# A change to a kernel

A Trainium2 kernel in raw Bass. Each change is traced through the code before it is run; then its result is given, and at the end why.

## The inputs

From the reference program:

~~~python
D_MODEL = 1024
BATCH = 1
SEQ = 512
DEPTH = 1
PLE_DIM = 256
NSA_HEADS = 8
NSA_GROUPS = 2
NSA_HPG = NSA_HEADS // NSA_GROUPS
HEAD_DIM = 64
CMP_LEN = 32
CMP_STRIDE = 16
CMP_HIDDEN = 256
SEL_LEN = 64
SEL_TOP = 16
WINDOW = 512
Q_BLOCK = 128
FORCE_SCORE = 1e4
CONV_CH = 512
CONV_WIDTH = 31
D_FF = 2816
FFN_CONV_WIDTH = 3
EPS = 1e-6
NEG = -1e30
NSA_Q = NSA_HEADS * HEAD_DIM
NSA_KV = 3 * 2 * NSA_GROUPS * HEAD_DIM
NSA_GATE = 3 * NSA_HEADS
CONV_IN = 2 * CONV_CH
MERGE = 2 * D_MODEL
N_IN = NSA_Q + NSA_KV + NSA_GATE + CONV_IN + MERGE
IN_SPLITS = (NSA_Q, NSA_Q + NSA_KV, NSA_Q + NSA_KV + NSA_GATE, NSA_Q + NSA_KV + NSA_GATE + CONV_IN)
DEPTH_2 = 2
N_MIXERS = 2
N_HEADS = 16
HEAD_DIM_2 = D_MODEL // N_HEADS
CONV_WIDTH_2 = 3
D_FF_2 = 4 * D_MODEL
N_ATTN = (DEPTH_2 + 1) // 2
N_CONV = DEPTH_2 // 2
RMS_EPS = 1e-6
NEG_INF = -1e30
_drawn_inputs = setup_inputs
def setup_inputs(seed=0):
    out = dict(first_inputs(seed))
    for name, value in second_inputs(seed + 1).items():
        if name != "x":
            out[name + "_2"] = value
    return out
def setup_inputs(seed=0):
    import zlib
    import numpy as np
    out = dict(_drawn_inputs(seed))
    spreads = {}
    factors = {'cmp_pos_k': 64.0,
     'cmp_pos_v': 8.0,
     'conv_b': 2.876,
     'conv_ln_b': 5.488,
     'b_conv_out': 3.117,
     'ffn_conv_b': 2.696,
     'g_ple': 5.619}
    for name, (base, spread) in spreads.items():
        noise = np.random.default_rng([zlib.crc32(name.encode()), seed]).standard_normal(out[name].shape)
        drawn = base * np.exp(spread * noise) if base else spread * noise
        out[name] = __import__('jax').numpy.asarray(drawn.astype(out[name].dtype))
    for name, factor in factors.items():
        out[name] = (out[name] * factor).astype(out[name].dtype)
    return out
~~~

## The kernel

This version passes the check below. Parts that the changes do not touch are left out, as marked.

~~~python
import math
from contextlib import ExitStack
import numpy as np
import concourse.bass as bass
from concourse import mybir
P = 128
S = 512
D = 1024
DC = D // P
HD = 64
NEG = -1e30
EPS = 1e-6
# ... lines 13 to 24 left out
QB = S // P
# ... lines 26 to 89 left out
def bank_table():
    U = layout_units()
    bank = {}
# ... lines 93 to 95 left out
        bank[glu_unit(t)] = (4, 5, 6, 0, 1, 2, 3, 0)[t]
    for n in range(4):
        bank[kv_unit(n)] = (1, 2, 3, 0)[n]
    bank[U["q0"]], bank[U["gates"]] = 2, 0
    for u in range(U["pairs"], U["mix"]):
        bank[u] = u % 2
# ... lines 102 to 109 left out
    bank.update(zip(range(U["forget"], U["fox"] + 3), (2, 4, 5, 6)))
    for u in range(U["fox"] + 3, U["fox_out"]):
        bank[u] = u % 2
    bank[U["fox"] + 5] = NB
# ... lines 114 to 118 left out
    before, holder = {}, {}
    for u in sorted(bank):
        before[u] = holder.get(bank[u])
# ... lines 122 to 136 left out
def slot_table(groups):
    done, passed = {}, 0
    for u in range(layout_units()["end"]):
        done[u] = ("unit_done", u + 1)
    for u0 in sorted(groups):
        for j in range(groups[u0] - 1):
            passed += 1
            done[u0 + j] = ("group_used", passed)
    return done
# ... lines 146 to 153 left out
def build(nc, x_in, p_in, weights, vectors, last_gain, out):
    U = layout_units()
    GROUPS = group_sizes()
    BANK, BANK_BEFORE = bank_table()
    SLOT_DONE = slot_table(GROUPS)
    with ExitStack() as ctx:
        def sb(name, shape, dt=F32, scope=ctx):
            tile = scope.enter_context(nc.sbuf_tensor(name, shape, dt))
            rest = -(-(-math.prod(shape[1:]) // 8) * 8) % LINE
            if rest:
                scope.enter_context(nc.sbuf_tensor(name + "_rest", [P, rest], F32))
            return tile
# ... lines 166 to 186 left out
        ones = sb("ones", [P, P])
        ones_r = sb("ones_r", [P, P], F32R)
# ... lines 189 to 193 left out
        head_sel = sb("head_sel", [P, 8])
# ... lines 195 to 244 left out
            p_raw = sb("p_raw", [P, 2, S], scope=ff)
            p_hi = sb("p_hi", [P, 2, S], F32R, ff)
            p_lo = sb("p_lo", [P, 2, S], F32R, ff)
        with ExitStack() as pl:
            E = sb("ple_e", [P, DC, S], scope=pl)
# ... lines 250 to 259 stand in the diff
            fprob = sb("fprob", [P, 2, 1280], scope=fx)
            fstat = sb("fstat", [P, 3, 2, QB], scope=fx)
            fpt_hi = sb("fpt_hi", [P, 2, S], F32R, fx)
            fpt_lo = sb("fpt_lo", [P, 2, S], F32R, fx)
            with ExitStack() as early:
                logf = sb("logf", [P, 4, S], scope=early)
            fo_hi = sb("fo_hi", [P, DC, S], F32R, fx)
# ... lines 267 to 273 stand in the diff
            c3t = sb("c3t", [P, 5, S], scope=c3)
        ps = ctx.enter_context(nc.psum_tensor("ps", [P, 8, S], F32))
        w_loaded = [sem(f"w_loaded{s}") for s in range(RAW)]
        w_hi_ready = sem("w_hi_ready")
        w_ready = sem("w_ready")
        unit_done = sem("unit_done")
        group_used = sem("group_used")
        bank_free = sem("bank_free")
# ... lines 282 to 292 left out
        def stage_sems(stage, *names):
            return {n: sem(f"{stage}_{n}") for n in names}
        s_glu = stage_sems("glu", "t", "sig", "pad")
        s_cmp = stage_sems("cmp", "dup", "blk", "hi", "lo", "gelu", "turned", "ghi", "glo", "out", "khi", "klo")
        s_kv = stage_sems("kv", "hi", "lo", "turned", "zero")
        s_gate = stage_sems("gate", "sig", "turned", "ready")
        s_mrg = stage_sems("merge", "sig", "conv")
        s_ln = stage_sems("ln", "sum", "mean", "cent", "sq", "acc", "var", "sd", "inv", "bc", "n", "act", "hi", "lo")
        s_mix = stage_sems("mix", "a", "b", "hi", "lo")
# ... lines 302 to 308 stand in the diff
        s_ple = stage_sems("ple", "phi", "plo", "epe", "e", "t", "sig", "g")
        s_c3 = stage_sems("c3", "t", "zz", "z2", "tap", "y", "hi")
        s_fin = stage_sems("last", "z", "sq", "bias", "root", "inv", "turned", "g", "out")
        last_gain_loaded = sem("last_gain_loaded")
        def vcol(name, i, n=1):
            return vec[:, ds(i + VEC[name], n)]
        def norm2_col(layer, which, i):
            return vec[:, ds(i + (VEC["norm2"] + (layer * 6 + which) * DC), 1)]
# ... lines 317 to 320 left out
        TURN_BANKS = [BANK[U["ple2"] + 2 + i] for i in (1, 2, 3)] + [NB] + [BANK[U["ple2"] + 6 + i] for i in range(4)]
# ... lines 322 to 352 left out
        def _(pool):
# ... lines 354 to 357 left out
            pool.memset(head_sel[:], 0.0).then_inc(c_pool, 1)
            pool.memset(own[:], 1.0).then_inc(c_pool, 1)
            pool.wait_ge(c_pool, 6)
            pool.affine_select(out=ident[:], in_=ident[:], compare_op=ALU.not_equal, fill=1.0, base=0,
                               pattern=[[-1, P]], channel_multiplier=1).then_inc(c_pool, 1)
            pool.affine_select(out=causal[:], in_=causal[:], compare_op=ALU.is_ge, fill=NEG, base=0,
                               pattern=[[-1, P]], channel_multiplier=1).then_inc(c_pool, 1)
            pool.affine_select(out=cmask[:], in_=cmask[:], compare_op=ALU.is_ge, fill=NEG, base=-31,
# ... lines 366 to 372 stand in the diff
                                   pattern=[[-2, 8]], channel_multiplier=1).then_inc(c_pool, 1)
            for g in range(2):
                cols = own[:, g * HD:(g + 1) * HD]
                pool.affine_select(out=cols, in_=cols, compare_op=ALU.is_ge, fill=0.0, base=(NC1 - 1, -NC1)[g],
                                   pattern=[[0, HD]], channel_multiplier=(-1, 1)[g]).then_inc(c_pool, 1)
            pool.wait_ge(c_pool, 16)
            def low(u):
                slot = u % RING
                pool.wait_ge(w_hi_ready, u + 1)
                pool.tensor_tensor(w_lo[:, slot, :], w_raw[:, u % RAW, :], w_hi[:, slot, :].bitcast(F32),
                                   ALU.subtract).then_inc(w_ready, 1)
# ... lines 384 to 389 left out
            for half in range(2):
                cols = slice(half * UW // 2, (half + 1) * UW // 2)
                pool.wait_ge(first_hi if half == 0 else w_hi_ready, 1)
                pool.tensor_tensor(w_lo[:, 0, cols], w_raw[:, 0, cols], w_hi[:, 0, cols].bitcast(F32),
                                   ALU.subtract).then_inc(first_ready if half == 0 else w_ready, 1)
            u = 1
            for n, u0, embed in ((5, U["forget"], False), (7, U["mlp1_up0"], False), (9, U["ple1"] + 2, True),
                                 (11, U["conv3"], False), (13, U["mlp2_up0"], False), (15, U["ple2"] + 2, True)):
                while u < u0 + (2 if embed else 3):
                    low(u)
                    u += 1
                add_squares(n, 1, 3)
                if embed:
                    low(u)
                    u += 1
                add_squares(n, 3, 4)
                low(u)
                add_squares(n, 4, 6)
                low(u + 1)
                add_squares(n, 6, DC)
                u += 2
            while u < U["end"]:
                low(u)
                u += 1
            pool.wait_ge(last_gain_loaded, 16)
            for t in range(DC):
                pool.wait_ge(bank_free, U["ple2"] + 2 + t + 1)
                pool.tensor_tensor(E[:, t, :], M[:, t, :], G[:, t // 4 * S:(t // 4 + 1) * S], ALU.mult).then_inc(s_fin["g"], 1)
        @block.tensor
        def _(pe):
# ... lines 420 to 427 left out
            def bank_here(u):
                if BANK_BEFORE[u] is not None:
                    pe.wait_ge(bank_free, BANK_BEFORE[u] + 1)
            def part(u, k0, k1, xh=xg_hi, xl=xg_lo, n=DC, ready=None):
# ... lines 432 to 434 left out
                for k in range(k0, k1):
# ... lines 436 to 438 left out
                    mm = three(ps[:, BANK[u], :], wh, xh[:, k, :], wl, xl[:, k, :], k == 0, k == n - 1)
# ... lines 440 to 443 left out
            def group(u0, k0, k1, xh=xg_hi, xl=xg_lo, ready=None, tiles=None):
                size = GROUPS[u0]
                for k in range(k0, k1):
                    if ready is not None:
                        ready(k)
                    for t in range(*(tiles or (0, size))):
# ... lines 450 to 452 left out
                        elif pos == (DC // 2 if u == 0 else 0):
# ... lines 454 to 457 left out
                        mm = three(ps[:, BANK[u0 + t], :], wh, xh[:, k, :], wl, xl[:, k, :], k == 0, k == DC - 1)
                        if k == DC - 1:
                            mm.then_inc(unit_done, 1)
                        elif pos == DC - 1:
                            mm.then_inc(group_used, 1)
            def group_begin(u0, prep, tile_here=None):
# ... lines 464 to 466 left out
                for t in range(size):
# ... lines 468 to 471 left out
                    pe.matmul(ps[:, BANK[u0 + t], :], wh, xg_hi[:, 0, :], start=True, stop=False)
                    pe.matmul(ps[:, BANK[u0 + t], :], wl, xg_hi[:, 0, :], start=False, stop=False)
                pe.wait_ge(prep_lo, DC * prep + 1)
                for t in range(size):
                    pe.matmul(ps[:, BANK[u0 + t], :], wblock(u0, t)[0], xg_lo[:, 0, :], start=False, stop=False)
# ... lines 477 to 496 left out
            def norm_spread(n):
                pe.wait_ge(inv_done, n)
                for tb in range(QB):
                    mm = pe.matmul(ps[:, NB, tb * P:(tb + 1) * P], rms_c[:, 1, tb:tb + 1].to_broadcast([P, P]), ident[:],
# ... lines 501 to 511 left out
            for _ in range(EARLY_IDLE):
                pe.matmul(ps[:, 0, 0:P], ones[:], ones[:], start=True, stop=True)
# ... lines 514 to 539 left out
            def values_turn(j):
                pe.wait_ge(bank_free, kv_unit(2 + j) + 1)
# ... lines 542 to 577 left out
            def head_scores(A, s, qi, terms):
                if s:
                    pe.wait_ge(A["exps"], 2 * s)
                n = (qi + 1) * P
                qs = slice(qi * P, n)
                for t, (a, b) in enumerate(terms):
                    for hd in range(2):
                        rows = slice(hd * HD, (hd + 1) * HD)
# ... lines 586 to 610 left out
            def cmp_scores(p):
                pe.wait_ge(bank_free, query_unit(p) + 1)
                if p:
                    pe.wait_ge(A1["exps"], 16 * p)
                for hd in range(2):
                    pe.matmul(ps[:, 2 + hd, 0:P], ident_r[:], cmp_mask_r[:].rearrange("p a b -> p (a b)"), start=True, stop=False)
                for qi in range(QB):
                    qs = slice(qi * P, (qi + 1) * P)
                    for t, (q, k) in enumerate(((q_hi, kc_hi), (q_hi, kc_lo), (q_lo, kc_hi))):
                        for hd in range(2):
                            rows = slice(hd * HD, (hd + 1) * HD)
# ... lines 622 to 635 left out
            def scores(j, qi):
                p, br, par = j // 2, j % 2, j // 2 % 2
# ... lines 638 to 655 left out
            for j in range(9):
                b = j - 1
                for i in range(QB):
# ... lines 659 to 668 left out
                    if j == 8 and i == 0:
                        pe.wait_ge(s_ln["sum"], 3)
                        pe.wait_ge(A1["exps"], 64)
                        pe.matmul(ps[:, 2, :], mean_ch[:], ln_sum[:], start=True, stop=True).then_inc(s_ln["mean"], 1)
                    if b >= 0:
                        if i:
                            values(b, i - 1)
                        elif b:
# ... lines 677 to 693 left out
            for tb in range(QB):
                mm = pe.matmul(ps[:, 3, tb * P:(tb + 1) * P], rms_c[:, 1, tb:tb + 1].to_broadcast([P, P]), ident[:], start=True, stop=True)
            mm.then_inc(s_ln["bc"], 1)
            pe.wait_ge(A1["olo"], 4)
            def mix_nsa(u):
                weights_here(u)
                bank_here(u)
                for k in range(4):
                    wh, wl = wblock(u, k)
                    three(ps[:, BANK[u], :], wh, o_hi[:, k, :], wl, o_lo[:, k, :], k == 0, k == 3)
            def mix_conv(u):
                for k in range(4):
                    wh, wl = wblock(u, 4 + k)
                    mm = three(ps[:, MIX_CONV[BANK[u]], :], wh, xg_hi[:, k, :], wl, xg_lo[:, k, :], k == 0, k == 3)
# ... lines 708 to 723 left out
            for kind, p in ffn_order(len(FF1_PARTS)):
# ... lines 725 to 733 left out
                elif kind == "up":
                    for u in range(u0, u0 + 2 * FF1_PARTS[p]):
                        unit(u)
                else:
                    hidden0 = U[f"ffn_up{p}"]
                    def hidden_here(k, hidden0=hidden0):
                        pe.wait_ge(bank_free, hidden0 + 2 * k + 2)
                    for u in range(u0, u0 + DC):
                        unit(u, h_hi[:, p % 2], h_lo[:, p % 2], FF1_PARTS[p], hidden_here if u == u0 else None)
            def embed_tiles(n, t0, t1):
                for t in range(t0, t1):
# ... lines 745 to 751 left out
                    for k in range(2):
                        if n < 2:
                            wh, wl = wblock(uu, 2 * m + k)
                            mm = three(ps[:, BANK[u], :], wh, p_hi[:, k, :], wl, p_lo[:, k, :], k == 0, k == 1)
                        else:
                            wh, wl = (w[:, uu % RING, k * S:(k + 1) * S] for w in (w_hi, w_lo))
                            ph, pl_ = (x[:, k, m * P:(m + 1) * P] for x in (p_hi, p_lo))
                            mm = three(ps[:, BANK[u], :], ph, wh, pl_, wl, k == 0, k == 1)
# ... lines 760 to 773 left out
            def idle(u0, n):
                for _ in range(n):
                    pe.matmul(ps[:, BANK[u0], :], ident_r[:], ident_r[:].unsqueeze(1).to_broadcast([P, QB, P]), start=True, stop=True)
# ... lines 777 to 787 left out
            u0 = U["fox"]
# ... lines 789 to 793 left out
                made[0] += n
            def fox_here(k):
                pe.wait_ge(A2["olo"], CREDIT + 2 * k + 2)
            def fill_out(k):
                group(U["fox_out"], k, k + 1, fo_hi, fo_lo, fox_here)
            pe.wait_ge(r_done, copies(5))
# ... lines 800 to 815 stand in the diff
                    pe.wait_ge(A2["lo"], CREDIT + 8 * p)
                    for tb in range(QB):
                        mm = pe.transpose(ps[:, 4, tb * P:(tb + 1) * P], fv[:, 0, tb * P:(tb + 1) * P], ident[:])
                    mm.then_inc(A2["vturned"], 1)
                def turn(hd, kb):
                    e = 8 * p + 4 * hd + kb
                    pe.wait_ge(A2["lo"], e + 1)
                    if kb == 0:
                        pe.wait_ge(A2["probs"], CREDIT + 8 * p + 7 + hd)
# ... lines 825 to 827 left out
                    mm.then_inc(A2["turned"], 1)
                def pv(hd, kb):
                    pe.wait_ge(A2["lo"], 8 * p + 4 * hd + kb + 1 + CREDIT)
                    o = ps[:, 6 + hd, kb * P:S]
                    ph, pl = (t[:, kb % 2, kb * P:S] for t in (fpt_hi, fpt_lo))
                    pe.matmul(o, fv_hi[:, kb, :], ph, start=kb == 0, stop=False)
                    pe.matmul(o, fv_hi[:, kb, :], pl, start=False, stop=False)
                    pe.matmul(o, fv_lo[:, kb, :], ph, start=False, stop=kb == QB - 1).then_inc(A2["pv"], 1)
                def more(i):
                    if p < 7:
                        fill(FOX_FILL[p][i])
# ... lines 839 to 845 stand in the diff
                scores(3); more(3)
                pe.wait_ge(A2["vlo"], p + 1)
                pe.wait_ge(A2["olo"], p * 2 + 1)
                turn(0, 0); turn(0, 1); more(4); pv(0, 0); turn(0, 2); more(5); pv(0, 1); turn(0, 3); more(6); pv(0, 2)
                turn(1, 0); pv(0, 3); turn(1, 1); more(7)
                pe.wait_ge(A2["olo"], p * 2 + 2)
                if p == 0:
                    pe.wait_ge(bank_free, u0 + 6)
# ... lines 854 to 861 left out
            def mlp(n, norm_n, prep):
                for kind, p in ffn_order(len(FF2_PARTS)):
# ... lines 864 to 868 left out
                    elif kind == "up":
                        for u in range(u0, u0 + DC):
                            unit(u)
                    else:
                        hidden0 = U[f"mlp{n}_up{p}"]
                        def hidden_here(k, hidden0=hidden0):
                            pe.wait_ge(bank_free, hidden0 + k + 1)
# ... lines 876 to 897 left out
            def gated_here(k):
                pe.wait_ge(bank_free, U["conv3"] + 3 * k + 3)
# ... lines 900 to 912 left out
            for h in range(2):
                for j in range(4):
# ... lines 915 to 917 left out
                    for kk, tb in (cells if h == 0 else sorted(cells, key=lambda c: c[1])):
# ... lines 919 to 927 left out
                        mm = three(ps[:, BANK[acc], :], xh, wh, xl, wl, k == 0, k == DC - 1)
                        if kk == 1 and tb == QB - 1:
                            mm.then_inc(unit_done, 1)
                        elif k == DC - 1:
# ... lines 932 to 934 left out
            for n in range(DC):
                tb, h = divmod(n, 2)
                if tb >= 2:
                    pe.wait_ge(bank_free, u0 + (6, 8)[tb - 2])
# ... lines 939 to 944 left out
        def _(dve):
            def scaled(u, out, done=bank_free):
                dve.wait_ge(unit_done, u + 1)
                dve.tensor_tensor(out, ps[:, BANK[u]:BANK[u] + 1, :], R[:], ALU.mult).then_inc(done, 1)
            def bank(u):
                return ps[:, BANK[u]:BANK[u] + 1, :]
            def low(out, x, hi, done):
                dve.tensor_tensor(out, x, hi.bitcast(F32), ALU.subtract).then_inc(done, 1)
# ... lines 953 to 964 left out
            def prep_low(prep, m, g):
                dve.wait_ge(prep_hi, DC * prep + m + 1)
                dve.scalar_tensor_tensor(xg_lo[:, m:m + 1, :], X[:, m:m + 1, :], g, xg_hi[:, m:m + 1, :].bitcast(F32),
                                         ALU.mult, ALU.subtract).then_inc(prep_lo, 1)
            dve.memset(ones[:], 1.0).then_inc(c_dve, 1)
# ... lines 970 to 972 left out
            for n, key in enumerate(("exps", "lo", "olo", "probs")):
                dve.memset(token[:, n + 1:n + 2], 0.0).then_inc(A2[key], CREDIT)
            dve.memset(token[:, 9:10], 0.0).then_inc(s_mrg["sig"], CREDIT)
            dve.wait_ge(c_dve, 1)
            for t in (vv_hi, vv_lo):
                for hd in range(2):
                    other = t[:, hd, :, :, (1 - hd) * HD:(2 - hd) * HD].rearrange("p a b c -> p (a b) c")
                    dve.tensor_scalar(other, ones[:, 0:HD].unsqueeze(1).to_broadcast([P, 2 * QB, HD]), 0.0, None,
# ... lines 981 to 1005 left out
            def glu_tile(i):
# ... lines 1007 to 1011 left out
                dve.tensor_tensor(glu[:, i:i + 1, PAD:PAD + S], T[:, i % 2:i % 2 + 1, :], bank(v), ALU.mult).then_inc(bank_free, 2 if i < 2 else 4)
            def blocks(kv, pos):
                for g in range(2):
                    src = kv_dup[:, 2 * kv + g, :].rearrange("p (c s) -> p s c", s=16)
                    for half in range(2):
                        o = blk[:, kv, 8 * half:8 * half + 8, g * NC1:(g + 1) * NC1]
                        at = VEC[pos] + 8 * half
                        dve.tensor_tensor(o, src[:, 0:16:2, half:half + NC1],
                                          vec[:, at:at + 8].unsqueeze(2).to_broadcast([P, 8, NC1]), ALU.add).then_inc(s_cmp["blk"], 1)
# ... lines 1021 to 1027 left out
            def kv_scaled(n, out):
                dve.wait_ge(unit_done, kv_unit(n) + 1)
                dve.tensor_tensor(out, bank(kv_unit(n)), R[:], ALU.mult).then_inc(bank_free, 2)
# ... lines 1031 to 1041 left out
            for j in range(4):
                uu = U["cmp_in"] + j
                dve.wait_ge(unit_done, uu + 1)
                dve.tensor_tensor(kv_dup[0:HD, j, :], ps[0:HD, BANK[uu], :], R[0:HD, 0, :], ALU.mult).then_inc(s_cmp["dup"], 1)
                dve.tensor_tensor(kv_dup[HD:P, j, 0:S - 1], ps[HD:P, BANK[uu], 1:S], R[HD:P, 0, 1:S], ALU.mult).then_inc(bank_free, 1)
            dve.memset(kc_f[:], 0.0).then_inc(s_cmp["out"], 1)
            dve.wait_ge(s_cmp["dup"], 4)
            dve.wait_ge(bank_free, U["cmp_in"] + 4)
# ... lines 1050 to 1053 left out
            dve.wait_ge(bank_free, glu_unit(1) + 1)
# ... lines 1055 to 1060 left out
            dve.wait_ge(bank_free, glu_unit(5) + 1)
# ... lines 1062 to 1068 left out
            dve.wait_ge(bank_free, kv_unit(1) + 1)
# ... lines 1070 to 1076 left out
            def query_low(p):
                dve.wait_ge(A1["qhi"], p + 1)
                dve.scalar_tensor_tensor(q_lo[:, p % 2:p % 2 + 1, :], bank(query_unit(p)), HD ** -0.5,
                                         q_hi[:, p % 2:p % 2 + 1, :].bitcast(F32), ALU.mult, ALU.subtract).then_inc(bank_free, 1)
# ... lines 1081 to 1087 left out
            dve.tensor_copy(kc_f[0:HD, 0:NC1], ps[0:HD, 4, 0:NC1]).then_inc(s_cmp["out"], 1)
            dve.tensor_copy(kc_f[HD:P, 0:NC1], ps[HD:P, 4, NC1:2 * NC1]).then_inc(s_cmp["out"], 1)
            dve.tensor_tensor(vc_f[:], ps[0:2 * NC1, 5, 0:P], own[:], ALU.mult).then_inc(s_cmp["out"], 1)
            dve.memset(token[:, 12:13], 0.0).then_inc(bank_free, 1)
# ... lines 1092 to 1097 left out
            def peak(A, e, par, st, qi, b):
                dve.wait_ge(A["scores"], e + 1)
                dve.tensor_reduce(st[:, 0, par, qi:qi + 1], ps[:, b, 0:(qi + 1) * P], AX.X, ALU.max, negate=True).then_inc(A["peak"], 1)
            def normalise(A, e, i, par, st, pr, qi, gate=None):
                dve.wait_ge(A["exps"], e + 1 + CREDIT)
                dve.wait_ge(A["probs"], i + CREDIT)
                dve.reciprocal(st[:, 2, par, qi:qi + 1], st[:, 1, par, qi:qi + 1]).then_inc(A["inv"], 1)
# ... lines 1105 to 1114 left out
            def head_normalise(A, s, qi, st, probs, gate=None):
                dve.wait_ge(A["exps"], 2 * s + 2)
# ... lines 1117 to 1140 left out
            def cmp_peak(p):
# ... lines 1142 to 1147 left out
                dve.tensor_tensor(prob_heads[p % 2], sc, c_stat[:, 0].unsqueeze(3).to_broadcast([P, 2, QB, NC1]),
                                  ALU.subtract).then_inc(s_cs["sub"], 1)
# ... lines 1150 to 1185 left out
            for j in range(9):
                p, br, b = j // 2, j % 2, j - 1
                for i in range(QB):
# ... lines 1189 to 1204 left out
                    if b >= 0:
                        if i == 0 and b % 2:
                            cmp_low(b // 2)
                        elif i == 0 and b:
# ... lines 1209 to 1216 left out
                    if j == 8 and i == 0:
                        dve.wait_ge(s_ln["mean"], 1)
                        for ct in range(CT):
                            dve.tensor_tensor(acc4[ct], acc4[ct], ps[:, 2, :], ALU.subtract).then_inc(s_ln["cent"], 1)
                    elif j == 8 and i < 3:
# ... lines 1222 to 1229 left out
            for ct in range(CT):
# ... lines 1231 to 1233 left out
                if ct >= 1:
                    dve.wait_ge(s_ln["hi"], ct)
                    low(xg_lo[:, ct - 1, :], acc4[ct - 1], xg_hi[:, ct - 1, :], s_ln["lo"])
            dve.wait_ge(s_ln["hi"], CT)
            low(xg_lo[:, CT - 1, :], acc4[CT - 1], xg_hi[:, CT - 1, :], s_ln["lo"])
            def mix(m, sigmoids):
# ... lines 1240 to 1243 left out
                conv = ps[:, MIX_CONV[BANK[u]]:MIX_CONV[BANK[u]] + 1, :]
# ... lines 1245 to 1247 left out
                dve.tensor_tensor(T[:, j:j + 1, :], T[:, j:j + 1, :], conv, ALU.add).then_inc(bank_free, 1)
                dve.wait_ge(s_mix["hi"], m + 1)
                low(y_lo[:, m:m + 1, :], T[:, j:j + 1, :], y_hi[:, m:m + 1, :], s_mix["lo"])
            for m in range(DC):
                mix(m, 2 if m < 4 else 4)
            def add_to(dst, m, u):
                dve.wait_ge(unit_done, u + 1)
                dve.tensor_tensor(dst[:, m:m + 1, :], dst[:, m:m + 1, :], bank(u), ALU.add).then_inc(bank_free, 1)
            def copy_to(dst, m, u):
                dve.wait_ge(unit_done, u + 1)
                dve.tensor_copy(dst[:, m:m + 1, :], bank(u)).then_inc(bank_free, 1)
# ... lines 1259 to 1265 left out
            def skip_embedding(n):
                dve.memset(token[:, 10 + n:11 + n], 0.0).then_inc(bank_free, 2)
            def p_low(n):
                dve.wait_ge(s_ple["phi"], n + 1)
                low(p_lo[:], p_raw[:], p_hi[:], s_ple["plo"])
# ... lines 1271 to 1273 left out
            for kind, p in ffn_order(len(FF1_PARTS)):
                u0 = U[f"ffn_{kind}{p}"]
                base = sum(FF1_PARTS[:p])
                if kind == "up":
                    for m in range(FF1_PARTS[p]):
                        tile, done = base + m, 2 * (base + m)
                        gate, val = bank(u0 + 2 * m), bank(u0 + 2 * m + 1)
                        for j, t in enumerate((gate, val)):
                            scaled(u0 + 2 * m + j, t, s_ffn["t"])
                            y = u4[:, j:j + 1, :]
                            dve.wait_ge(s_ffn["t2"], done + j + 1)
                            dve.scalar_tensor_tensor(y[:, :, 1:S], t[:, :, 0:S - 1], vcol("ffn_w", tile + 22 * j + 44), y[:, :, 1:S],
                                                     ALU.mult, ALU.add).then_inc(s_ffn["tap"], 1)
                            dve.wait_ge(s_ffn["tap"], done + j + 1)
                            dve.scalar_tensor_tensor(y[:, :, 2:S], t[:, :, 0:S - 2], vcol("ffn_w", tile + 22 * j), y[:, :, 2:S],
                                                     ALU.mult, ALU.add).then_inc(s_ffn["conv"], 1)
                        dve.wait_ge(s_ffn["gelu"], base + m + 1)
                        dve.wait_ge(s_ffn["conv"], done + 2)
                        dve.tensor_tensor(gate, gate, u4[:, 1:2, :], ALU.mult).then_inc(s_ffn["h"], 1)
                        dve.wait_ge(s_ffn["hhi"], base + m + 1)
                        dve.tensor_tensor(h_lo[:, p % 2, m:m + 1, :], gate, h_hi[:, p % 2, m:m + 1, :].bitcast(F32),
                                          ALU.subtract).then_inc(bank_free, 2)
                elif p < len(FF1_PARTS) - 1:
# ... lines 1297 to 1302 left out
            def ple_gate(n, norm_n, dst):
# ... lines 1304 to 1312 left out
                for m in range(DC):
# ... lines 1314 to 1316 left out
                    elif m and m >= at_once:
# ... lines 1318 to 1325 left out
                    else:
                        dve.tensor_tensor(M[:, m:m + 1, :], E[:, m:m + 1, :], t, ALU.mult).then_inc(bank_free, 1)
# ... lines 1328 to 1343 left out
            u0 = U["fox"]
            def fox_scaled(n):
                if n % 3 < 2:
                    scaled(u0 + n, bank(u0 + n), A2["qk"])
                else:
                    scaled(u0 + n, fv[:])
# ... lines 1350 to 1361 stand in the diff
            dve.tensor_tensor(f0, ps[:, BANK[uu], :], R[:, 0, :], ALU.mult).then_inc(bank_free, 1)
            fox_scaled(0)
            fox_scaled(1)
            dve.memset(f3, 1.0).then_inc(s_fg["dve"], 1)
            dve.wait_ge(bank_free, uu + 1)
            dve.tensor_scalar(f1, f0, vec[:, VEC["b_forget"]:VEC["b_forget"] + 1], 0.0, ALU.add, ALU.min).then_inc(s_fg["dve"], 1)
# ... lines 1368 to 1372 left out
            dve.tensor_tensor(f0, f2, f1, ALU.subtract).then_inc(s_fg["dve"], 1)
            dve.wait_ge(s_fg["dve"], 3)
            dve.tensor_tensor_scan(c_rows[:], f3, f0, 0.0, ALU.mult, ALU.add).then_inc(s_fg["dve"], 1)
            dve.wait_ge(s_fg["act"], 4)
            dve.wait_ge(s_fg["dve"], 4)
            for first in (32, 96):
                rows = slice(first, first + 32)
# ... lines 1380 to 1386 stand in the diff
                if p == 7:
                    return
                while counted[1] < counted[0]:
                    fox_low(counted[1])
                    counted[1] += 1
                ended = 5 if (p, i) == (0, 0) else fox_made(p, i) // DC
# ... lines 1393 to 1395 left out
            def fox_pair(p):
                e0 = 8 * p
                def mx(qi):
                    for hd in range(2):
                        peak(A2, e0 + 2 * qi + hd, hd, fstat, qi, 2 + hd)
                def nrm(qi):
                    for hd in range(2):
                        e = e0 + 2 * qi + hd
                        normalise(A2, e, e, hd, fstat, fprob[:, hd, :], qi)
                def lo(hd, kb):
                    split_turned(A2, e0 + 4 * hd + kb, kb % 2, (fpt_hi, fpt_lo), kb)
                def out_low(hd):
                    rows = slice(hd * HD, (hd + 1) * HD)
                    dve.wait_ge(A2["ohi"], 2 * p + hd + 1)
                    low(fo_lo[rows, p:p + 1, :], ps[rows, 6 + hd:7 + hd, :], fo_hi[rows, p:p + 1, :], A2["olo"])
# ... lines 1411 to 1414 left out
                dve.wait_ge(A2["vhi"], p + 1)
                low(fv_lo[:], ps[:, 4, :].rearrange("p (a b) -> p a b", b=P), fv_hi[:], A2["vlo"])
# ... lines 1417 to 1439 left out
            def post(k, n, layer, which, after, prep=None):
                norm_inverse(n)
                dve.wait_ge(bcast_done, n)
                def branch(m):
                    dve.scalar_tensor_tensor(after[m % 2], M[:, m:m + 1, :], norm2_col(layer, which, m), ps[:, NB:NB + 1, :],
# ... lines 1445 to 1462 left out
            def mlp(k):
                for kind, p in ffn_order(len(FF2_PARTS)):
                    u0 = U[f"mlp{k + 1}_{kind}{p}"]
                    if kind == "up":
                        for m in range(DC):
# ... lines 1468 to 1472 left out
                            low(h_lo[:, p % 2, m:m + 1, :], t, h_hi[:, p % 2, m:m + 1, :], bank_free)
                    elif p == 0:
# ... lines 1475 to 1477 left out
                    elif p < len(FF2_PARTS) - 1:
# ... lines 1479 to 1490 left out
            for m in range(DC):
# ... lines 1492 to 1507 left out
                dve.tensor_tensor(cy_lo[:, m:m + 1, :], b, cy_hi[:, m:m + 1, :].bitcast(F32), ALU.subtract).then_inc(bank_free, 3)
# ... lines 1509 to 1514 left out
            def gated(t):
                dve.wait_ge(s_ple["sig"], 2 * DC + t + 1)
                dve.tensor_tensor(M[:, t:t + 1, :], E[:, t:t + 1, :], bank(u0 + t), ALU.mult).then_inc(bank_free, 1)
# ... lines 1518 to 1542 left out
        def _(act):
            def copy_hi(out, x, done, scale=1.0):
                act.activation(out, x, ACT.Copy, scale=scale).then_inc(done, 1)
# ... lines 1546 to 1554 left out
            def bank(u):
                return ps[:, BANK[u]:BANK[u] + 1, :]
            def taken(u):
                act.wait_ge(bank_free, u + 1)
# ... lines 1559 to 1600 left out
            act.activation(ones_r[:], ones[:], ACT.Copy).then_inc(c_act, 1)
# ... lines 1602 to 1665 left out
            def exps(A, e, par, st, pr, qi, b):
                act.wait_ge(A["peak"], e + 1)
                act.activation(pr[:, P_OFF[qi]:P_OFF[qi] + (qi + 1) * P], ps[:, b, 0:(qi + 1) * P], ACT.Exp,
                               bias=st[:, 0, par, qi:qi + 1], accum_out=st[:, 1, par, qi:qi + 1]).then_inc(A["exps"], 1)
# ... lines 1670 to 1672 left out
            def head_exps(A, s, qi, st, probs):
                act.wait_ge(A["peak"], s + 1)
                for hd in range(2):
                    act.activation(probs[:, hd, P_OFF[qi]:P_OFF[qi] + (qi + 1) * P], ps[:, 2 + hd, 0:(qi + 1) * P], ACT.Exp,
                                   bias=st[:, 0, hd, qi:qi + 1], accum_out=st[:, 1, hd, qi:qi + 1]).then_inc(A["exps"], 1)
# ... lines 1678 to 1703 left out
            for j in range(9):
                p, br, b = j // 2, j % 2, j - 1
                for i in range(QB):
# ... lines 1707 to 1711 left out
                    if b >= 0:
                        if i == 0 and b % 2:
                            cmp_high(b // 2)
                        elif i == 0 and b:
# ... lines 1716 to 1725 left out
                    elif j == 8 and i == 2:
# ... lines 1727 to 1733 left out
            for ct in range(CT):
# ... lines 1735 to 1737 left out
                copy_hi(xg_hi[:, ct, :], conv_acc[:, ct, :], s_ln["hi"])
# ... lines 1739 to 1741 left out
            def mix(m):
                taken(U["mix"] + m)
                copy_hi(y_hi[:, m:m + 1, :], T[:, m % 2:m % 2 + 1, :], s_mix["hi"])
# ... lines 1745 to 1754 left out
            def p_high(n):
                act.wait_ge(p_loaded, 16 * (n + 1))
                copy_hi(p_hi[:], p_raw[:], s_ple["phi"])
# ... lines 1758 to 1765 left out
            for kind, p in ffn_order(len(FF1_PARTS)):
                u0 = U[f"ffn_{kind}{p}"]
                base = sum(FF1_PARTS[:p])
                if kind == "up":
                    for m in range(FF1_PARTS[p]):
                        first = (7, 8, 9)
                        ahead = first[m] if p == 0 and m < len(first) else 2 * m + 2 + RING
                        gate = bank(u0 + 2 * m)
                        for j in range(2):
# ... lines 1775 to 1778 left out
                            act.wait_ge(s_ffn["t"], 2 * (base + m) + j + 1)
                            tile = m + base + 22 * j
                            act.activation(u4[:, j:j + 1, :], bank(u0 + 2 * m + j), ACT.Identity, bias=vcol("ffn_b", tile),
                                           scale=vcol("ffn_w", tile + 88)).then_inc(s_ffn["t2"], 1)
                        act.wait_ge(s_ffn["conv"], 2 * (base + m) + 1)
                        act.activation(gate, u4[:, 0:1, :], ACT.Gelu_apprx_tanh).then_inc(s_ffn["gelu"], 1)
                        act.wait_ge(s_ffn["h"], base + m + 1)
                        copy_hi(h_hi[:, p % 2, m:m + 1, :], gate, s_ffn["hhi"])
                elif p < len(FF1_PARTS) - 1:
# ... lines 1788 to 1807 left out
            def ple_gate(n, norm_n, src):
# ... lines 1809 to 1815 left out
                for m in range(DC):
                    if m + 1 < at_once:
                        gate(m + 1)
                    elif m and m >= at_once:
# ... lines 1820 to 1845 left out
            norm_root(4)
            before_group(5, U["forget"], lambda m: norm2_col(0, 0, m), lambda m: act.wait_ge(final_x, m + 1))
            highs(U["forget"] + 1 + RING)
            u0 = U["fox"]
            def fox_high(n):
                p, which, par = n // 3, n % 3, n // 3 % 2
# ... lines 1852 to 1858 stand in the diff
            act.wait_ge(s_fg["act"], 1)
            act.activation(f2, f2, ACT.Exp, scale=-1.0).then_inc(s_fg["act"], 1)
            fox_high(0)
            fox_high(1)
            act.wait_ge(s_fg["act"], 2)
            act.activation(f2, f2, ACT.Ln, bias=ones[:, 0:1]).then_inc(s_fg["act"], 1)
            fox_high(2)
            act.wait_ge(s_fg["dve"], 4)
            act.activation(c_hi[:], c_rows[:], ACT.Copy).then_inc(s_fg["act"], 1)
# ... lines 1868 to 1874 left out
            def fox_pair(p):
                e0 = p * 8
                def ex(qi):
                    for hd in range(2):
                        exps(A2, e0 + 2 * qi + hd, hd, fstat, fprob[:, hd, :], qi, 2 + hd)
                def hi(hd, kb):
                    turned_hi(A2, e0 + (4 * hd + kb), kb % 2, fpt_hi, kb)
                def out_hi(hd):
                    rows = slice(hd * HD, (hd + 1) * HD)
                    act.wait_ge(A2["pv"], e0 + 4 * (hd + 1))
                    copy_hi(fo_hi[rows, p:p + 1, :], ps[rows, 6 + hd:7 + hd, :], A2["ohi"])
# ... lines 1886 to 1888 left out
                act.wait_ge(A2["vturned"], p + 1)
                copy_hi(fv_hi[:], ps[:, 4, :].rearrange("p (a b) -> p a b", b=P), A2["vhi"])
# ... lines 1891 to 1898 left out
            def post(k, n, u0, layer, which, embed=None):
# ... lines 1900 to 1909 left out
                before_group(n + 1, u0, lambda m: norm2_col(layer, which, m), made)
# ... lines 1911 to 1915 left out
            def mlp(k):
                for kind, p in ffn_order(len(FF2_PARTS)):
                    u0 = U[f"mlp{k + 1}_{kind}{p}"]
                    if kind == "up":
                        for m in range(DC):
# ... lines 1921 to 1925 left out
                            copy_hi(h_hi[:, p % 2, m:m + 1, :], bank(u0 + m), s_mlp["hi"])
                    elif p < len(FF2_PARTS) - 1:
# ... lines 1928 to 1943 left out
            for m in range(DC):
# ... lines 1945 to 1948 left out
                copy_hi(cy_hi[:, m:m + 1, :], bank(u0 + 3 * m), s_c3["hi"])
# ... lines 1950 to 1986 left out
def _pack(w, rows=None, cols=None):
# ... lines 1988 to 2052 left out
    for u0, n in group_sizes().items():
# ... lines 2054 to 2092 left out
~~~

## The check

Each version is built for the chip and then run in the instruction-level simulator with its race detector on. The run must end, and the outputs must be finite and agree with the reference within bounds. A version can fail by a data race, a semaphore race, a deadlock, NaN or inf, wrong values, a read of memory that it has not written, or a refusal by the build. The simulator fills memory that was never written with NaN and refuses most reads of bytes that still belong to an earlier tile.

## Change 1, to the kernel above

~~~diff
--- before.py
+++ after.py
@@ -250,10 +250,8 @@
             G = sb("last_gain", [P, D], scope=pl)
             fin = sb("fin", [P, 20], scope=pl)
         with ExitStack() as fx:
-            fq_hi = sb("fq_hi", [P, 2, S], F32R, fx)
-            fq_lo = sb("fq_lo", [P, 2, S], F32R, fx)
-            fk_hi = sb("fk_hi", [P, 2, S], F32R, fx)
-            fk_lo = sb("fk_lo", [P, 2, S], F32R, fx)
+            fq = sb("fq", [P, 2, 2, 2, S], F32R, fx)
+            fk = sb("fk", [P, 2, 2, 2, S], F32R, fx)
             fv = sb("fv", [P, 1, S], scope=fx)
             fv_hi = sb("fv_hi", [P, QB, P], F32R, fx)
             fv_lo = sb("fv_lo", [P, QB, P], F32R, fx)
@@ -267,7 +265,6 @@
             fo_lo = sb("fo_lo", [P, DC, S], F32R, fx)
             c_rows = sb("c_rows", [P, S], scope=fx)
             c_hi = sb("c_hi", [P, S], F32R, fx)
-            c_head = sb("c_head", [P, S], F32R, fx)
         with ExitStack() as c3:
             cy_hi = sb("cy_hi", [P, DC, S], F32R, c3)
             cy_lo = sb("cy_lo", [P, DC, S], F32R, c3)
@@ -302,7 +299,7 @@
         att_names = ("scores", "peak", "exps", "inv", "probs", "turned", "hi", "lo", "pv", "ohi", "olo")
         A1 = stage_sems("nsa", *att_names, "q", "qhi")
         s_cs = stage_sems("cmp_att", "scores", "sub", "exp", "stat", "probs")
-        A2 = stage_sems("fox", *att_names, "qk", "qkhi", "vturned", "vhi", "vlo", "crow")
+        A2 = stage_sems("fox", *att_names, "qk", "qkhi", "vturned", "vhi", "vlo", "crow", "qklo", "kdup0", "kdup1", "ones")
         s_fg = stage_sems("forget", "dve", "act")
         s_ffn = stage_sems("ffn", "tap", "conv", "t2", "gelu", "h", "hhi", "t")
         s_mlp = stage_sems("mlp", "t", "r", "s", "hi")
@@ -366,7 +363,7 @@
                                pattern=[[P, QB], [-16, NCP]], channel_multiplier=1).then_inc(c_pool, 1)
             pool.affine_select(out=valid[:], in_=valid[:], compare_op=ALU.is_ge, fill=0.0, base=-31,
                                pattern=[[P, QB], [0, 1]], channel_multiplier=1).then_inc(c_pool, 1)
-            for n, (first, base) in enumerate(((0, 0), (32, 0), (64, -1), (96, -1))):
+            for n, (first, base) in enumerate(((0, -1), (32, -1), (64, 0), (96, 0))):
                 rows = head_sel[first:first + 32, :]
                 pool.wait_ge(c_pool, 10 + n)
                 pool.affine_select(out=rows, in_=rows, compare_op=ALU.not_equal, fill=1.0, base=base,
@@ -800,16 +797,13 @@
             fill(ahead)
             def fox_pair(p):
                 par = p % 2
-                q, k = (fq_hi[:, par, :], fq_lo[:, par, :]), (fk_hi[:, par, :], fk_lo[:, par, :])
                 def scores(qi):
                     e, n = 8 * p + 2 * qi, (qi + 1) * P
-                    pe.wait_ge(A2["exps"], e + 2)
                     qs = slice(qi * P, n)
-                    for t, (a, b) in enumerate(((q[0][:, qs], k[0]), (q[0][:, qs], k[1]), (q[1][:, qs], k[0]), (ones_r, c_head))):
-                        for hd in range(2):
-                            rows = slice(hd * HD, (hd + 1) * HD)
-                            pe.matmul(ps[:, 2 + hd, 0:n], a[rows, :], b[rows, 0:n], start=t == 0, stop=False)
                     for hd in range(2):
+                        pe.wait_ge(A2["exps"], e + hd + 1)
+                        for t in range(2):
+                            pe.matmul(ps[:, 2 + hd, 0:n], fq[:, par, hd, t, qs], fk[:, par, hd, t, 0:n], start=t == 0, stop=False)
                         pe.matmul(ps[:, 2 + hd, qs], ident_r[:], causal_r[:], start=False, stop=True).then_inc(A2["scores"], 1)
                 def v_turn():
                     pe.wait_ge(bank_free, u0 + 3 * p + 3)
@@ -839,7 +833,11 @@
                     elif i < DC - 1:
                         fill_out(i)
                 pe.wait_ge(bank_free, u0 + 3 * p + 2)
-                pe.wait_ge(A2["crow"], p + 1)
+                pe.wait_ge(A2["qklo"], 2 * p + 2)
+                pe.wait_ge(A2["crow"], 2 * p + 2)
+                pe.wait_ge(A2[f"kdup{par}"], 32 * (p // 2 + 1))
+                if p == 0:
+                    pe.wait_ge(A2["ones"], 4)
                 scores(0); more(0)
                 scores(1); v_turn(); more(1)
                 scores(2); more(2)
@@ -1350,12 +1348,16 @@
             def fox_low(n):
                 p, which, par = n // 3, n % 3, n // 3 % 2
                 if which == 0:
-                    dve.wait_ge(A2["qkhi"], 2 * p + 1)
-                    dve.scalar_tensor_tensor(fq_lo[:, par:par + 1, :], bank(u0 + n), HD ** -0.5, fq_hi[:, par:par + 1, :].bitcast(F32),
-                                             ALU.mult, ALU.subtract).then_inc(bank_free, 1)
+                    dve.wait_ge(A2["qkhi"], 4 * p + 2)
+                    for hd, done in ((0, A2["qklo"]), (1, bank_free)):
+                        rows, other = (slice(h * HD, (h + 1) * HD) for h in (hd, 1 - hd))
+                        dve.scalar_tensor_tensor(fq[other, par, hd, 1, :], ps[rows, BANK[u0 + n], :], HD ** -0.5,
+                                                 fq[rows, par, hd, 1, :].bitcast(F32), ALU.mult, ALU.subtract).then_inc(done, 1)
                 elif which == 1:
-                    dve.wait_ge(A2["qkhi"], 2 * p + 2)
-                    low(fk_lo[:, par:par + 1, :], bank(u0 + n), fk_hi[:, par:par + 1, :], bank_free)
+                    dve.wait_ge(A2["qkhi"], 4 * p + 4)
+                    for hd, done in ((0, A2["qklo"]), (1, bank_free)):
+                        rows = slice(hd * HD, (hd + 1) * HD)
+                        low(fk[rows, par, hd, 1, :], ps[rows, BANK[u0 + n], :], fk[rows, par, hd, 0, :], done)
             uu = U["forget"]
             dve.wait_ge(unit_done, uu + 1)
             f0, f1, f2, f3 = (logf[:, n, :] for n in range(4))
@@ -1380,7 +1382,10 @@
                 low(c_rows[rows, :], c_rows[rows, :], c_hi[rows, :], s_fg["dve"])
             dve.wait_ge(s_fg["dve"], 6)
             def head_rows(p):
-                dve.tensor_scalar(c_head[:], c_rows[:], head_sel[:, p:p + 1], None, ALU.mult).then_inc(A2["crow"], 1)
+                for hd in range(2):
+                    other = slice((1 - hd) * HD, (2 - hd) * HD)
+                    dve.tensor_scalar(fk[other, p % 2, hd, 0, :], c_rows[other, :], head_sel[other, p:p + 1], None,
+                                      ALU.mult).then_inc(A2["crow"], 1)
             head_rows(0)
             counted = [3, 3]
             def fox_evict(p, i):
@@ -1852,7 +1857,21 @@
                 highs(u0 + n + 1 + RING)
                 if which < 2:
                     act.wait_ge(A2["qk"], 2 * p + which + 1)
-                    copy_hi((fq_hi, fk_hi)[which][:, par:par + 1, :], bank(u0 + n), A2["qkhi"], (HD ** -0.5, 1.0)[which])
+                for hd in range(2):
+                    rows, other = (slice(h * HD, (h + 1) * HD) for h in (hd, 1 - hd))
+                    if which == 0:
+                        copy_hi(fq[rows, par, hd, :, :], ps[rows, BANK[u0 + n], :].unsqueeze(1).to_broadcast([HD, 2, S]), A2["qkhi"], HD ** -0.5)
+                    elif which == 1:
+                        copy_hi(fk[rows, par, hd, 0, :], ps[rows, BANK[u0 + n], :], A2["qkhi"])
+                    else:
+                        if hd == 0:
+                            act.wait_ge(A2["qkhi"], 4 * p + 4)
+                        act.dma_start(fk[other, par, hd, 1, :].bitcast(F32), fk[rows, par, hd, 0, :].bitcast(F32)).then_inc(A2[f"kdup{par}"], 16)
+            for par in range(2):
+                for hd in range(2):
+                    other = slice((1 - hd) * HD, (2 - hd) * HD)
+                    copy_hi(fq[other, par, hd, 0, :].rearrange("p (a b) -> p a b", b=P), ones[other, :].unsqueeze(1).to_broadcast([HD, QB, P]),
+                            A2["ones"])
             taken(U["forget"])
             f0, f1, f2, f3 = (logf[:, n, :] for n in range(4))
             act.activation(f2, f0, ACT.Abs, bias=vec[:, VEC["b_forget"]:VEC["b_forget"] + 1]).then_inc(s_fg["act"], 1)
~~~

### Trace

1. Hunks in order.
- Allocation: four [P,2,S] tensors become `fq` and `fk`, each [P,2,2,2,S] F32R, indexed parity, head, term.
- `c_head` is dropped.
- A2 gains `qklo`, `kdup0`, `kdup1`, `ones`.
- `head_sel` bases become -1, -1, 0, 0.
- PE `scores` uses two 128-row matmuls per head plus the mask, in banks 2 and 3, and waits on `exps` per head.
- The pair start waits on `qklo`, `crow`, `kdup`, `ones`.
- DVE `fox_low` works per head, with crossed partitions for q.
- `head_rows` writes into `fk`.
- ACT `fox_high` makes per-head copies and two DMAs for `which == 2`, and a prologue writes ones.

2. Space. `fq` and `fk` hold 8*512*4 = 16 KiB each per partition. The four old tensors held 16 KiB together, and `c_head` 2 KiB. Growth is 14 KiB in the fx scope. Some of the other scopes are left out, so no total can be formed.

3. Do the operands hold the right algebra? Take hd=0: rows 0..63, other 64..127.
- Term 0 of `fq`: q_hi on rows, ones on other. Term 0 of `fk`: k_hi on rows, the selected `c_rows` on other. The sum is q_hi·k_hi + c.
- Term 1 of `fq`: q_hi on rows (the broadcast copy fills both terms), then q_lo on other. Term 1 of `fk`: k_lo on rows, k_hi on other (the DMA). The sum is q_hi·k_lo + q_lo·k_hi.

These are the four products of the old loop. The shift by 64 is the same on both sides, so the head dimensions match.

4. Does `head_sel` follow the swap? Head 0 now takes its c from partitions 64..127, where base 0 marks row j' = 2p. Head 1 takes partitions 0..63, where base -1 marks 2p+1. The low part sits in rows 32.. and 96.., one block of each half. The old bases were the mirror image. Whether each 32-row block of `c_rows` holds all 16 heads depends on `_pack` and the bias layout, which are left out. Only even columns being present in the lower blocks would break this, and no printed line says so.

5. Who writes every byte before `scores(0)` of p=0, and which wait covers it?
- q_hi and k_hi: ACT, `qkhi` reaches 4. DVE `fox_low(0)` waits 2 and `fox_low(1)` waits 4, so the PE waits on their results cover the copies.
- q_lo and k_lo, hd 0: `qklo`, one per q and one per k, so 2. PE waits `2 * p + 2` = 2.
- hd 1: `bank_free`, covered by `u0 + 3 * p + 2`.
- c rows: two increments, PE waits 2.
- Duplicates: two DMAs of 16, PE waits 32.
- Ones: parity by head gives 4, PE waits 4.

At p=3: `qkhi` 14 and 16, `qklo` 8, `crow` 8, `kdup1` 32*(1+1)=64. At p=7: `qklo` 16, `crow` 16, `kdup1` 128. All agree with the increments. The ones regions, `fq[other, par, hd, 0, :]`, are never rewritten, since the q copy touches `rows` only and q_lo goes to term 1.

6. Are the DMAs ordered? `act.wait_ge(A2["qkhi"], 4 * p + 4)` waits for completion of ACT's own k copies before the first issue, and the second follows it. Both sides are bitcast to F32, so no cast is asked of the hardware queue; the Trainium skill's page on DMA reserves casts for GpSimd. Both DMAs share a semaphore, but PE waits for their full sum, so an early partial count cannot pass. Could pair p+2 add to the same parity early? Its k copy overwrites slots that pair p reads, so its ordering behind pair p's scores carries the DMA too. The exact call place in ACT's pair loop is left out.

7. Can the new `kdup` wait close a cycle? The DMA is issued in `fox_high(3p+2)`, while the v tile was formerly needed only after `scores(1)`. If ACT reached that call only after `ex(0)` of pair p, PE and ACT would wait on each other. For p=0, `fox_high(2)` stands before the pairs. For p=1, PE waits `bank_free, u0 + 6` inside pair 0, so tile 5 is evicted in pair 0. For p=7, DVE's `fox_evict` returns at once, so tile 23 is done by pair 6. Between them `FOX_FILL` is left out. Five tiles ended at (0,0), and the two end points fit three tiles per pair, ahead of need. No cycle appears in the printed lines.

8. Reuse of banks 2 and 3: PE waits `e + hd + 1`. The earlier `exps` on bank 2+hd has index e-2+hd, and the count after it is CREDIT+e-1+hd. The old wait `e + 2` for index e-1 fits CREDIT = 2, so the new one is exact. The start of bank 2 after the forget unit is covered by `bank_free` u0+2. ACT may read bank 3 while PE writes bank 2, which are different banks.

9. Does releasing the bank on hd 1 leave the hd 0 read open? Both are DVE instructions on one strict FIFO queue, the hd 1 instruction comes later, and its increment fires on its completion. The hd 0 results, which PE reads, have their own `qklo`. ACT's reads of the bank precede both through `qkhi`.

10. Is crossing partitions legal? `fq[other, ...]` is written from `ps[rows, ...]` and `fq[rows, ...]`. Starts are 0 and 64. There is one PSUM and one SBUF tensor input, so the two-SBUF-input quadrant hazard is absent. Shapes are [64,512] throughout. The in-place neighbour `fq[rows, par, hd, 1]` is disjoint from the output. In `head_rows`, `c_rows[other]` and `head_sel[other]` share a quadrant.

11. ACT shapes: [64,2,512] from a stride-0 PSUM broadcast, and [64,4,128] from `ones`, which is fp32 written long before. Outputs are F32R and contiguous. Both are legal.

12. Write after read on `fk[other, p%2, hd, 0, :]`: the old single `c_head` forced `head_rows(p)` behind pair p-1's scores. The new target was last read by pair p-2, which is earlier in PE order.

13. The ones prologue writes `fq` earlier than any fx write before. Its bytes may have belonged to `E` or FFN tensors. `before_group(5, ...)` waits on `final_x` up to m+1 for each m, and DVE made those after reading `E`. That orders the old readers. Whether the longer fx scope newly covers `p_raw`, reloaded for a later embedding, depends on left-out lines.

14. One builder question: the DMA writes F32R matmul operands through an F32 view. The bits are already rounded, so values are right. The Trainium skill does not say whether the builder demands a rounding producer. The passing code fills zeros in `vv_hi` by `tensor_scalar` rather than memset, which keeps that risk alive.

15. Weighing: algebra, counts and bank reuse agree on every printed line. Open risks are the unseen space total, the F32 view of the DMA, and the aliasing of the longer scope. The riskiest new access is the PE read of `fk[other, par, hd, 1, :]` written by DMA, closed by `pe.wait_ge(A2[f"kdup{par}"], 32 * (p // 2 + 1))`. The forecast is a pass.

Verdict before the run: it passes the check (chance of passing: 70 in 100).

### Result

The version passed the check. It also gave the right result on a Trainium2 chip.

## Why change 1 passed

A near version failed with a semaphore race:

~~~text
SemaphoreRace: Activation (I-17509) increments semaphore 211:fox_kdup from 32 to 48 and is not ordered after PE (I-6383)'s wait for it >= 32, which can be met by Activation (I-17489) (incremented it to 16), Activation (I-17490) (incremented it to 32) and also by Activation (I-17490) (incremented it to 32) and this update: on hardware the wait may pass after either.
~~~

From that version to this one:

~~~diff
--- before.py
+++ after.py
@@ -300,5 +300,5 @@
         A1 = stage_sems("nsa", *att_names, "q", "qhi")
         s_cs = stage_sems("cmp_att", "scores", "sub", "exp", "stat", "probs")
-        A2 = stage_sems("fox", *att_names, "qk", "qkhi", "vturned", "vhi", "vlo", "crow", "qklo", "kdup", "ones")
+        A2 = stage_sems("fox", *att_names, "qk", "qkhi", "vturned", "vhi", "vlo", "crow", "qklo", "kdup0", "kdup1", "ones")
         s_fg = stage_sems("forget", "dve", "act")
         s_ffn = stage_sems("ffn", "tap", "conv", "t2", "gelu", "h", "hhi", "t")
@@ -836,5 +836,5 @@
                 pe.wait_ge(A2["qklo"], 2 * p + 2)
                 pe.wait_ge(A2["crow"], 2 * p + 2)
-                pe.wait_ge(A2["kdup"], 32 * (p + 1))
+                pe.wait_ge(A2[f"kdup{par}"], 32 * (p // 2 + 1))
                 if p == 0:
                     pe.wait_ge(A2["ones"], 4)
@@ -1867,5 +1867,5 @@
                         if hd == 0:
                             act.wait_ge(A2["qkhi"], 4 * p + 4)
-                        act.dma_start(fk[other, par, hd, 1, :].bitcast(F32), fk[rows, par, hd, 0, :].bitcast(F32)).then_inc(A2["kdup"], 16)
+                        act.dma_start(fk[other, par, hd, 1, :].bitcast(F32), fk[rows, par, hd, 0, :].bitcast(F32)).then_inc(A2[f"kdup{par}"], 16)
             for par in range(2):
                 for hd in range(2):
~~~

The easiest place to break is PE's wait on the duplicate of the high keys. ACT issues two DMAs per pair, each `.then_inc(A2[f"kdup{par}"], 16)`, and PE reads both results after `pe.wait_ge(A2[f"kdup{par}"], 32 * (p // 2 + 1))`.

The near version had one `kdup` and the wait `32 * (p + 1)`. ACT may issue pair 1's first DMA (likely I-17509) before PE has passed pair 0's wait for 32. The message says that I-17489 and I-17490 can meet this wait, and so can I-17490 and the later update. The count then no longer says which duplicate has landed. The skill's DMA page gives the chip side: a DMA raises its semaphore engine by engine, so DMAs in flight on one semaphore can fill each other's count.

With one semaphore per parity, pair 1 counts on `kdup1` and cannot touch the wait on `kdup0`. The next increment of `kdup0` belongs to pair 2. Its copy overwrites the `fk` slot that pair 0's scores read, so it must follow those scores and hence PE's wait. The calls that place it there are left out; the clean run supports that order. Two DMAs of one pair may share a semaphore, because PE waits for their full sum.

The trace in hindsight. Step 6 decided it: it asked whether pair p+2 could add to the same parity early, and tied that DMA to the reuse of the slot. It never asked what pair p+1 would do to a single counter, so the purpose of the split by parity goes unnamed. Step 5's counts hold on recount: 64 on `kdup1` at p=3 and 128 at p=7. Steps 2, 4, 6, 7 and 13 leaned on left-out lines. The passed check settles the space, the head layout, the absence of a cycle and the reuse of memory by the longer scope; it also shows that the builder accepts the F32 view of step 14. The chip run gave the right result as well.

To carry over. When DMAs for successive iterations are counted on one semaphore, check that the next iteration's increment is ordered after the current wait or after the increments that this wait counts; with one semaphore per buffer parity, check the same for the iteration that reuses the buffer.
